# A change to a kernel

A Trainium2 kernel in raw Bass. Each change is traced through the code before it is run; then its result is given, and at the end why.

## The inputs

From the reference program:

~~~python
D_MODEL = 1024
BATCH = 1
SEQ = 128
DEPTH = 2
DEC_BATCH = 1
DEC_SEQ = 512
PAST_LEN = 256
GRID_W = 64
MLA_HEADS = D_MODEL // 128
MLA_NOPE = 64
MLA_ROPE = 32
MLA_V = 64
MLA_Q_RANK = 384
MLA_KV_RANK = 256
ROPE_BASE = 10000.0
Q_BLOCK = 128
HG_HEADS = D_MODEL // 256
HG_DK = 64
HG_DV = 64
HG_CHUNK = 16
HG_Z_CLIP = 60.0
MASK_NEG = -1e30
RW_HEADS = D_MODEL // 256
RW_HD = 64
RW_W_RANK = 64
RW_A_RANK = 64
RW_G_RANK = 128
RW_GN_EPS = 64e-5
N_EXPERTS = 16
EXPERT_FF = 1024
EC_FACTOR = 2
MLA_WIDTH = MLA_HEADS * MLA_V
HG_KW = HG_HEADS * HG_DK
HG_WIDTH = HG_HEADS * HG_DV
RW_WIDTH = RW_HEADS * RW_HD
MIX_WIDTH = MLA_WIDTH + HG_WIDTH + RW_WIDTH
MLA_COLS = MLA_Q_RANK + MLA_KV_RANK + MLA_ROPE
HG_COLS = 3 * HG_KW + 2 * HG_WIDTH
RW_COLS = 3 * RW_WIDTH + 2 * RW_W_RANK + 2 * RW_A_RANK + RW_G_RANK
IN_COLS = MLA_COLS + HG_COLS + RW_COLS
DEEPNORM_ALPHA = (2 * DEPTH) ** 0.25
DEEPNORM_BETA = (8 * DEPTH) ** -0.25
LN_EPS = 1e-5
RMS_EPS = 1e-6
~~~

The reference program's inputs, by name, type and shape:

~~~text
x_prompt: float32 [1, 128, 1024]
x_sample: float32 [1, 512, 1024]
cache_ckv: float32 [1, 2, 256, 256]
cache_krope: float32 [1, 2, 256, 32]
state_hgrn: float32 [1, 2, 2, 4, 64, 64]
state_rwkv: float32 [1, 2, 2, 4, 64, 64]
c: float32 [1, 1024]
c_ctx: float32 [1024]
ada_w: float32 [2, 1024, 6144]
ada_b: float32 [2, 6144]
w_in: float32 [2, 1024, 3104]
mla_q_norm: float32 [2, 384]
mla_w_uq: float32 [2, 384, 768]
mla_kv_norm: float32 [2, 256]
mla_w_ukv: float32 [2, 256, 1024]
hg_lb_logits: float32 [2, 2, 256]
hg_norm: float32 [2, 256]
rw_mu: float32 [2, 2, 1152]
rw_w0: float32 [2, 2, 256]
rw_w2: float32 [2, 2, 64, 256]
rw_a0: float32 [2, 2, 256]
rw_a2: float32 [2, 2, 64, 256]
rw_g2: float32 [2, 128, 256]
rw_k_k: float32 [2, 256]
rw_k_a: float32 [2, 256]
rw_r_k: float32 [2, 256]
rw_gn_w: float32 [2, 256]
rw_gn_b: float32 [2, 256]
w_out: float32 [2, 1024, 1024]
ln_g: float32 [2, 2, 1024]
ln_b: float32 [2, 2, 1024]
router: float32 [2, 1024, 16]
ex_w1: float32 [2, 16, 1024, 1024]
ex_w3: float32 [2, 16, 1024, 1024]
ex_w2: float32 [2, 16, 1024, 1024]
~~~

## The kernel

This version passes the check below. Parts that the changes do not touch are left out, as marked.

~~~python
from contextlib import ExitStack
import numpy as np
import concourse.bass as bass
from concourse import mybir
F32 = mybir.dt.float32
U32 = mybir.dt.uint32
ALU = mybir.AluOpType
ACT = mybir.ActivationFunctionType
AX = mybir.AxisListType.X
P = 128
DEPTH, DM, NPR, NSM = 2, 1024, 128, 512
NTOK = NPR + NSM
# ... lines 13 to 20 left out
HH, HD = 4, 64
HG0 = MLA_COLS
RW0 = HG0 + 5 * HH * HD
NRW = 9
NE, FF = 16, 1024
CAPS, CAPP = 2 * NSM // NE, 2 * NPR // NE
CAP = CAPS + CAPP
WIDE = 96
ORDER = (((0, CAPS, 0, 1), (CAPS, CAP, CAPS, 0)), ((0, CAPS, WIDE - CAPS, 1), (CAPS, CAP, 0, 0)))
C = 64
NCH = NTOK // C
# ... lines 32 to 35 left out
PAD = NTOK + 3
TOKC = MLA_COLS + HH * HD
HGT = 6
WRING = 6
def pad_at(n):
    return n + 1 + (n >= NPR)
# ... lines 42 to 88 left out
PC = {}
# ... lines 90 to 92 left out
    PC[_name] = _n
    _n += _w
NPC = _n
def layout(i):
    f = lambda n: np.asarray(i[n])
    cols = lambda a: a.reshape(DEPTH, -1, P).transpose(0, 2, 1)
# ... lines 99 to 132 left out
class Chain:
    def __init__(self, eng, sem, at=0):
        self.eng, self.sem, self.n = eng, sem, at
    def add(self, ins):
        self.n += 1
        ins.then_inc(self.sem, 1)
        return self.n
    def join(self):
        self.eng.wait_ge(self.sem, self.n)
    def link(self, ins):
        self.add(ins)
        self.join()
def program(nc, d, o, taps=(), depth=DEPTH, stop=99):
    ctx = ExitStack()
    used = []
    with ctx:
# ... lines 149 to 168 left out
        pcol = sb("pcol_sb", [P, NPC])
        prow = sb("prow_sb", [P, 3, 256])
        eps = sb("eps_sb", [P, 3])
        arena = sb("arena", [P, ARENA])
# ... lines 173 to 175 left out
        def part(at, *shape, rows=P, dt=F32):
            n = int(np.prod(shape))
            v = arena[0:rows, at:at + n]
            if dt != F32:
                v = v.bitcast(dt)
            if len(shape) > 1:
                names = "abcdef"[:len(shape)]
                v = v.rearrange(f"p ({' '.join(names)}) -> p {' '.join(names)}", **dict(zip(names, shape)))
            return v, at + n
        hT, a0 = part(0, KD, NTOK)
        mixT = hT
        hgT, a1 = part(a0, HGT, NTOK)
        rwT, a2 = part(a1, NRW, PAD)
# ... lines 189 to 192 left out
        def chain(kind, eng):
            c = Chain(eng, chains[kind], count[kind])
            return c
        def done(kind, c):
            count[kind] = c.n
        S = {n: sem(n) for n in ("ld_const", "tap", "st_y")}
# ... lines 199 to 258 left out
        e.scT, e.lball, e.lb, e.oml, e.modc, e.pcol = scT, lball, lb, oml, modc, pcol
        e.prow, e.eps, e.ps, e.mod_d, e.h2_d, e.part = prow, eps, ps, mod_d, h2_d, part
        e.hT, e.mixT, e.hgT, e.rwT, e.tok, e.gT, e.a0 = hT, mixT, hgT, rwT, tok, gT, a0
        e.a1, e.a2, e.FREE, e.chains, e.count, e.chain = a1, a2, FREE, chains, count, chain
        e.done = done
# ... lines 264 to 299 left out
def phase_modulation(e):
    nc, d, l, S = e.nc, e.d, e.l, e.S
# ... lines 302 to 308 left out
    with nc.Block() as block:
        @block.sync
        def _(sp):
# ... lines 312 to 318 left out
            sp.dma_start(e.pcol[:, :], d["pcol"][l]).then_inc(S["ld_par"], 16)
# ... lines 320 to 357 left out
def phase_project(e):
    nc, d, l, S, ps = e.nc, e.d, e.l, e.S, e.ps
# ... lines 360 to 367 left out
    with nc.Block() as block:
# ... lines 369 to 402 left out
        def place(n):
            kind, a, b = groups[n]
            if kind == "T":
                c0, c1 = (NPR, NTOK) if b else (0, NPR)
                if a < HGT:
                    dst = e.hgT[:, a, c0:c1]
                elif a < HGT + NRW:
                    dst = e.rwT[:, a - HGT, pad_at(c0):pad_at(c0) + c1 - c0]
                else:
                    dst = e.gT[:, a - HGT - NRW, c0:c1]
# ... lines 413 to 417 left out
        def _(act):
            for n in range(0, len(groups), 2):
                act.wait_ge(S["pj_ps"], n + 1)
                kind, a, b = groups[n]
                if kind == "x":
                    g = 1 if a else 0
                    for k in range(4):
                        kk = 4 * b + k
                        i = nc.scalar.activation(e.hT[:, kk, a * P:(a + 1) * P], ps[:, n % 8, k * P:(k + 1) * P], ACT.Identity,
                                                 bias=e.modc[:, g, 0, kk:kk + 1], scale=e.modc[:, g, 1, kk:kk + 1])
                else:
                    dst, src = place(n)
                    i = nc.scalar.activation(dst, src, ACT.Copy)
                i.then_inc(S["pj_act"], 1)
        @block.vector
        def _(dve):
            v = e.chain("dve", dve)
            for col in (0, pad_at(NPR) - 1, PAD - 1):
                v.add(nc.vector.memset(e.rwT[:, :, col:col + 1], 0.0))
# ... lines 437 to 449 left out
            e.done("dve", v)
ATTENTION_SEMS = (
    "st_cache", "ld_mla", "q_norm", "kv_norm", "rms", "tq_ps", "tq_ev", "tk_ps", "tk_ev", "v_ps", "v_ev", "krot_ps",
    "k_rope0", "k_rope", "qk_ps", "qk_free", "sc_ps", "sc_neg", "sc_exp", "pt_ps", "pt_sb", "pv_ps", "pv_o", "mo_ps",
    "mo_ev",
)
def phase_attention(e):
    nc, d, o, l, S, ps, tok = e.nc, e.d, e.o, e.l, e.S, e.ps, e.tok
    NKEY = NTOK + PAST
# ... lines 459 to 462 left out
    cqT, z = e.part(z, 3, NTOK)
# ... lines 464 to 466 left out
    QT, z = e.part(z, 2, NTOK, rows=QK)
    Kh, z = e.part(z, 2, NKEY, rows=QK)
# ... lines 469 to 471 left out
    negm, z = e.part(z, NH * TILES)
    rsum, z = e.part(z, NH * TILES)
    rinv, z = e.part(z, NH * TILES)
    assert z <= ARENA
# ... lines 476 to 481 stand in the diff
    proj = ("q_grid", "rot", "q_ctx", "k_grid", "k_rest")
    with nc.Block() as block:
        @block.sync
        def _(sp):
# ... lines 486 to 494 left out
        def head_product(pe, h, g):
# ... lines 496 to 502 left out
            if kind in ("q_grid", "q_ctx"):
                c0, c1 = (NPR, NTOK) if kind == "q_grid" else (0, NPR)
# ... lines 505 to 507 left out
            elif kind == "rot":
                i = nc.tensor.matmul(ps[NOPE:QK, 7, :], e.rot[NOPE:QK, :], QT[NOPE:QK, b, NPR:NTOK], start=True, stop=True)
            else:
                c0, c1 = (NPR + PAST, NKEY) if kind == "k_grid" else (0, NPR + PAST)
# ... lines 512 to 515 left out
        def keys(t):
            return (0, NPR) if t == 0 else (NPR, NKEY)
        @block.tensor
        def _(pe):
# ... lines 520 to 547 left out
            nc.tensor.matmul(ps[NOPE:QK, 6, :], e.rot[NOPE:QK, :], Kh[NOPE:QK, 0, NPR + PAST:], start=True, stop=True
# ... lines 549 to 553 left out
            def scores(i):
                h, t = units[i]
                if t == 0:
                    pe.wait_ge(S["qk_free"], 5 * (h + 1))
                    pe.wait_ge(S["k_rope"], 1)
# ... lines 559 to 581 left out
            for i, (h, t) in enumerate(units):
# ... lines 583 to 586 left out
                if i == 1:
                    pe.wait_ge(S["k_rope"], 1)
# ... lines 589 to 608 left out
        def _(act):
            a = e.chain("act", act)
# ... lines 611 to 614 left out
            a.add(nc.scalar.activation(st[:, 0:TILES], st[:, 0:TILES], ACT.Sqrt, bias=e.eps[:, 0:1], scale=1.0 / QR))
            nc.scalar.activation(st[:, TILES:], st[:, TILES:], ACT.Sqrt, bias=e.eps[:, 0:1], scale=1.0 / KVR).then_inc(S["rms"], 1)
            for t in range(TILES):
                act.wait_ge(S["tq_ps"], t + 1)
                for k in range(3):
                    m = nc.scalar.activation(cqT[:, k, t * P:(t + 1) * P], ps[:, 2 * (t % 4), k * P:(k + 1) * P], ACT.Copy,
                                             scale=e.pcol[:, PC["qn"] + k:PC["qn"] + k + 1])
                m.then_inc(S["tq_ev"], 1)
            for t in range(KT):
                act.wait_ge(S["v_ps"], t + 1)
                nc.scalar.activation(V[:, t, :], ps[:, t % 4, :], ACT.Copy).then_inc(S["v_ev"], 1)
            def head_evacuate(h, g):
# ... lines 627 to 630 left out
                if kind[0] == "q":
                    c0, c1 = (NPR, NTOK) if kind == "q_grid" else (0, NPR)
                    m = nc.scalar.activation(QT[:, b, c0:c1], ps[0:QK, 7, 0:c1 - c0], ACT.Copy)
                else:
                    c0, c1 = (NPR + PAST, NKEY) if kind == "k_grid" else (0, NPR + PAST)
                    m = nc.scalar.activation(Kh[0:NOPE, b, c0:c1], ps[0:NOPE, 7, 0:c1 - c0], ACT.Copy)
                m.then_inc(S["qk_free"], 1)
            def exponent(i):
# ... lines 639 to 644 left out
                nc.scalar.activation(pr[:, i % 2, 0:c1 - c0], sc[:, 0:c1 - c0], ACT.Exp, bias=negm[:, i:i + 1], scale=SCALE,
# ... lines 646 to 654 left out
            for t in range(TILES):
                act.wait_ge(S["mo_ps"], t + 1)
                nc.scalar.activation(e.mixT[:, 0:4, t * P:(t + 1) * P], ps[:, t % 4, :].rearrange("p (k n) -> p k n", k=4),
                                     ACT.Copy).then_inc(S["mo_ev"], 1)
            e.done("act", a)
        @block.gpsimd
# ... lines 661 to 666 stand in the diff
            dve.wait_ge(S["rms"], 1)
            v.link(nc.vector.reciprocal(st[:, :], st[:, :]))
            for t in range(TILES):
                nc.vector.tensor_scalar(tok[:, t, 0:QR], tok[:, t, 0:QR], st[:, t:t + 1], None, ALU.mult).then_inc(S["q_norm"], 1)
            for t in range(TILES):
                nc.vector.scalar_tensor_tensor(tok[:, t, QR:QR + KVR], tok[:, t, QR:QR + KVR], st[:, TILES + t:TILES + t + 1],
                                               e.prow[:, 0, :], ALU.mult, ALU.mult).then_inc(S["kv_norm"], 1)
            for t in range(KT):
                dve.wait_ge(S["tk_ps"], t + 1)
                at = 0 if t == 0 else (NPR + PAST + (t - 1) * P if t < TILES else NPR + (t - TILES) * P)
# ... lines 677 to 679 left out
            g0 = NPR + PAST
            v.join()
# ... lines 682 to 685 left out
            def rotate(h):
# ... lines 687 to 692 left out
                v.link(nc.vector.tensor_tensor(QT[NOPE:QK, b, NPR:NTOK], QT[NOPE:QK, b, NPR:NTOK], e.rope[NOPE:QK, 0, :], ALU.mult))
                nc.vector.tensor_tensor(QT[NOPE:QK, b, NPR:NTOK], QT[NOPE:QK, b, NPR:NTOK], r1, ALU.add).then_inc(S["qk_free"], 1)
# ... lines 695 to 724 left out
            e.done("dve", v)
HGRN_SEMS = (
    "st_state", "ld_hg", "hg_mask", "hg_zero", "hg_s0", "hg_q", "hg_z", "hg_e", "hg_prep", "hg_kl0", "lv0", "lv1", "at_ps", "at_sb",
    "oh_ps", "ou_sb", "kr_ps", "kr_sb", "kv_ps", "st_new", "hg_state", "hg_g", "hg_o", "hg_sq", "hg_ss", "hg_rt", "hg_on",
)
def phase_hgrn(e):
    nc, d, o, l, S, ps, tok = e.nc, e.d, e.o, e.l, e.S, e.ps, e.tok
# ... lines 732 to 734 left out
    qz = e.mixT[:, 4:8, :].rearrange("p (a b) n -> p a b n", a=2)
    oT = tok[:, :, 0:2 * P].rearrange("p t (a n) -> p t a n", a=2)
    vcol = MLA_COLS
    kT, z = e.part(e.FREE, 4, NTOK)
# ... lines 739 to 745 stand in the diff
        v, z = e.part(z, 2, P); Rb.append(v)
        v, z = e.part(z, 2, P); KRt.append(v)
        v, z = e.part(z, 2, 2, 2, HD); Sst.append(v)
    Sfin, z = e.part(z, 2, 2, HD)
# ... lines 750 to 752 left out
    assert z <= ARENA, z
    sq = kT[:, 0:2, :].rearrange("p a n -> p (a n)").rearrange("p (t a n) -> p t a n", t=TILES, a=2)
    rs = kT[:, 2:4, :]
    og = am[:, 0, 0:2 * NTOK].rearrange("p (a n) -> p a n", a=2)
    units = [(0, 0), (0, 1), (1, 0), (4, 1), (2, 0), (3, 1), (3, 0), (2, 1), (4, 0), (1, 1)]
    U = len(units)
    last = ((4, 0), (1, 1))
    NG = 5
# ... lines 761 to 767 stand in the diff
        c.add(eng.tensor_copy(Pd, f[:, 2 * dr:2 * dr + 2, cols]))
        c.link(eng.memset(Rd, 1.0))
        yield
        near, far = (0, 1) if dr == 0 else (1, 0)
        for j in range(LV):
            h = 1 << j
            n = P // (2 * h)
            for a in range(2):
                c.add(eng.tensor_tensor(
                    QL[dr][:, j, a].rearrange("p b (n h) -> p b n h", h=h),
                    qz[:, a, :, cols].rearrange("p b (n s h) -> p b n s h", s=2, h=h)[:, :, :, far, :],
                    halves(Pd, h, far)[:, a:a + 1].to_broadcast([P, 2, n, h]), ALU.mult))
                yield
            if j:
                c.add(eng.tensor_tensor(halves(KL[dr][:, j - 1], h, near), halves(k, h, near), halves(Rd, h, near), ALU.mult))
                yield
            c.join()
            edge = h - 1 if dr == 0 else 0
            c.link(eng.tensor_tensor(halves(Rd, h, near), halves(Rd, h, near),
                                     halves(Pd, h, far)[:, :, :, edge:edge + 1].to_broadcast([P, 2, n, h]), ALU.mult))
            yield
# ... lines 789 to 800 stand in the diff
    with nc.Block() as block:
        @block.sync
        def _(sp):
            e.clear_last(sp)
            sp.dma_start(hgf, d["hgf"]).then_inc(S["hg_mask"], 16)
            sp.wait_ge(S["hg_s0"], 1)
            for dr in range(2):
                for b in range(2):
                    sp.dma_start(Sst[dr][b * HD:(b + 1) * HD, 1, :, b, :],
# ... lines 810 to 816 left out
        def _(act):
            a = e.chain("act", act)
            for i, (c0, c1) in enumerate(parts):
                act.wait_ge(S["hg_z"], i + 1)
                a.add(nc.scalar.activation(kT[:, :, c0:c1], f[:, :, c0:c1], ACT.Sigmoid, scale=-1.0))
                a.join()
# ... lines 823 to 828 left out
                a.join()
                nc.scalar.activation(q[:, :, c0:c1], q[:, :, c0:c1], ACT.Silu).then_inc(S["hg_q"], 1)
            for u, (t, dr) in enumerate(units):
                if (t, dr) in last:
                    continue
                act.wait_ge(S["kr_ps"], u + 1)
                if u >= 2:
                    act.wait_ge(S["kv_ps"], u - 1)
                nc.scalar.activation(KRt[dr], ps[:, 7, 0:2 * P].rearrange("p (a b) -> p a b", a=2), ACT.Copy
# ... lines 838 to 841 left out
            for p in range(2):
                act.wait_ge(S["hg_ss"], p + 1)
                nc.scalar.activation(rs[:, p, :], ps[:, 2 * p:2 * p + 2, :].rearrange("p a b -> p (a b)")[:, 0:NTOK], ACT.Sqrt,
                                     bias=e.eps[:, 0:1], scale=1.0 / HD).then_inc(S["hg_rt"], 1)
            e.done("act", a)
        @block.gpsimd
        def _(pool):
            c = e.chain("pool", pool)
# ... lines 850 to 852 left out
            c.join()
            k = 0
            for u, (t, dr) in enumerate(units):
                if dr == 0:
                    continue
                if k < 2:
                    pool.wait_ge(S["hg_prep"], k + 1)
# ... lines 860 to 866 stand in the diff
                pool.wait_ge(S["lv1"], k)
            e.done("pool", c)
        @block.tensor
        def _(pe):
            def scores(u):
                t, dr = units[u]
                cols = slice(t * P, (t + 1) * P)
                def level(hp, j, dst):
                    nc_k = kT[:, 2 * dr + hp, cols] if j == 1 else KL[dr][:, j - 2, hp, :]
                    return nc.tensor.matmul(dst, nc_k, QL[dr][:, j - 1, hp].rearrange("p b n -> p (b n)"), start=True, stop=True)
                pe.wait_ge(S[f"lv{dr}"], u // 2 + 1)
                for g in range(NG):
                    if u:
                        pe.wait_ge(S["at_sb"], NG * (u - 1) + g + 1)
                    if g < 4:
                        two = ps[:, g, :].rearrange("p (b n) -> p b n", b=2)
                        if g % 2 == 0:
                            nc.tensor.matmul(two[:, :, 0:P], kT[:, 2 * dr + g // 2, cols], qz[:, g // 2, :, cols], start=True, stop=True)
# ... lines 885 to 889 left out
                    else:
                        for hp in range(2):
                            m = level(hp, LV, ps[:, g, hp * P:(hp + 1) * P])
                    m.then_inc(S["at_ps"], 1)
            def out(u):
# ... lines 895 to 898 left out
                if t:
                    if k == 1:
                        pe.wait_ge(S["ld_hg"], 64)
                    else:
                        pe.wait_ge(S["st_new"], u - 1)
# ... lines 904 to 910 stand in the diff
                        r = slice(b * HD, (b + 1) * HD)
                        h = 2 * hp + b
                        vals = tok[:, t, vcol + h * HD:vcol + (h + 1) * HD]
                        at = 2 * hp * 512 + b * 256
                        nc.tensor.matmul(whole[r], vals, am[:, u % 2, at:at + P], start=t == 0, stop=False)
                        for j in range(1, LV + 1):
                            hf = 1 << (j - 1)
                            at = (2 * hp * 512 + b * 256 + P + (j - 1) * HP if j <= 2 else
                                  (2 * hp + 1) * 512 + b * 256 + (j - 3) * HP if j < LV else 4 * 512 + h * HP)
                            m = nc.tensor.matmul(whole[r].rearrange("p (n s h) -> p n s h", s=2, h=hf)[:, :, 1 - dr, :], vals,
                                                 am[:, u % 2, at:at + HP], start=False, stop=j == LV)
                m.then_inc(S["oh_ps"], 1)
            for u, (t, dr) in enumerate(units):
                scores(u)
                if (t, dr) not in last:
# ... lines 926 to 929 left out
                    m.then_inc(S["kr_ps"], 1)
                if u:
                    out(u - 1)
                if (t, dr) not in last:
                    pe.wait_ge(S["kr_sb"], u + 1)
                    for hh in range(HH):
# ... lines 936 to 946 left out
        def _(dve):
            v = e.chain("dve", dve)
            for c0, c1 in parts:
                nc.vector.tensor_scalar(f[:, :, c0:c1], f[:, :, c0:c1], 60.0, -60.0, ALU.min, ALU.max).then_inc(S["hg_z"], 1)
                if c0 == 0:
                    for dr in range(2):
                        v.add(nc.vector.memset(Sst[dr], 0.0))
                    v.join()
                    dve.sem_inc(S["hg_s0"], 1)
            def prepare(i):
# ... lines 957 to 960 left out
                    v.add(nc.vector.tensor_scalar(kT[:, c, c0:c1], kT[:, c, c0:c1], e.oml[:, c:c + 1], None, ALU.mult))
                v.join()
                dve.sem_inc(S["hg_prep"], 1)
            def run_levels(u):
                if u < 4:
# ... lines 966 to 972 stand in the diff
            def collect(u):
                t, dr = units[u]
                dve.wait_ge(S["oh_ps"], u + 1)
                src = ps[:, 5 + u % 2, 0:2 * P].rearrange("p (a n) -> p a n", a=2)
# ... lines 977 to 981 left out
            def state(u):
# ... lines 983 to 987 left out
                if t == 0:
                    v.link(nc.vector.tensor_copy(Sfin[:, dr], src))
                    dve.sem_inc(S["hg_state"], 1)
                else:
                    dve.wait_ge(S["ld_hg"], 64)
                    for a in range(2):
                        for b in range(2):
                            r = slice(b * HD, (b + 1) * HD)
                            v.add(nc.vector.scalar_tensor_tensor(Sst[dr][r, (k + 1) % 2, a, b], Sst[dr][r, k % 2, a, b],
                                                                 Ft[r, u, a:a + 1], src[r, a], ALU.mult, ALU.add))
                    v.join()
                dve.sem_inc(S["st_new"], 1)
# ... lines 1000 to 1005 left out
            for u, (t, dr) in enumerate(units):
                for g in range(NG):
                    dve.wait_ge(S["at_ps"], NG * u + g + 1)
                    if g == 0 and u >= 2:
                        dve.wait_ge(S["oh_ps"], u - 1)
# ... lines 1011 to 1029 left out
            dve.sem_inc(S["hg_o"], 1)
            dve.wait_ge(S["hg_g"], 1)
            tiled = lambda a: a.rearrange("p (t n) -> p t n", t=TILES)
            for p in range(2):
                v.add(nc.vector.scalar_tensor_tensor(tiled(og[:, p, :]), tiled(e.gT[:, p, :]), e.pcol[:, PC["hn"] + p:PC["hn"] + p + 1],
                                                     oT[:, :, p, :], ALU.mult, ALU.mult))
            for p in range(2):
                dve.wait_ge(S["hg_rt"], p + 1)
                v.link(nc.vector.reciprocal(rs[:, p, :], rs[:, p, :]))
# ... lines 1039 to 1045 stand in the diff
    "ro_ev", "dxy_ps", "ls", "m_sb", "mt_ps", "mt_sb", "xy", "xy1",
)
def phase_rwkv(e):
    nc, d, o, l, S, ps = e.nc, e.d, e.o, e.l, e.S, e.ps
    R = slice(0, NTOK)
    HI, LO = slice(C, P), slice(0, C)
# ... lines 1052 to 1060 stand in the diff
    KBt, z = e.part(z, 2, 4, P)
    RH, z = e.part(z, HH, HD)
    Sm, z = e.part(z, 4, 2, HD)
    Sn, z = e.part(z, 4, 2, HD)
    S0, z = e.part(z, 4, HD)
# ... lines 1066 to 1068 left out
    Yst, z = e.part(z, 2, TILES, HH, P)
    sq, _ = e.part(yst0, NCH * HH * HD, rows=C)
    Ms, z1 = e.part(e.a0, 2, HH, P)
    Mj, z1 = e.part(z1, 2, 2, HH, P)
    assert z1 <= e.a1
# ... lines 1074 to 1087 stand in the diff
    g2, z = e.part(z, HH * HD)
    assert z <= ARENA, z
    cut = ((NPR, NTOK), (0, NPR))
    DECAY = -float(np.exp(-0.5))
    steps = [(0, 1), (1, 0)] + [(2 + i, NCH - 1 - i) for i in range(NCH - 2)]
    NS = len(steps)
    LVC = 5
    def blockrow(c):
        return slice(C * (c % 2), C * (c % 2) + C)
    first = (True, False) + (True,) * 4 + (False,) * 4
    pc = e.pcol
    def col(name, i):
        return pc[:, PC[name] + i:PC[name] + i + 1]
    def ck(c):
        return slice(C * c, C * c + C)
    def by_chunk(a):
        return a.rearrange("p (c t) -> p c t", t=C)
    lora = [(w, dr, pair, i) for w in range(2) for dr in range(2) for pair in range(2) for i in range(2)]
    with nc.Block() as block:
        @block.sync
        def _(sp):
            e.clear_last(sp)
            sp.dma_start(wwa, d["w_wa"][l]).then_inc(S["ld_rw"], 16)
            sp.dma_start(g2, d["w_g2"][l]).then_inc(S["ld_rw"], 16)
            sp.dma_start(S0, d["s_rw"][l].rearrange("d a p v -> p (d a) v")).then_inc(S["ld_rw"], 16)
            sp.wait_ge(S["rw_fin"], 1)
            for dr in range(2):
                for par in range(2):
                    sp.dma_start(o["n_rw"][0, l, dr].rearrange("(a b) v k -> b v a k", a=2)[par],
                                 So[par * HD:(par + 1) * HD, 2 * dr:2 * dr + 2, par * HD:(par + 1) * HD]).then_inc(S["st_rw"], 16)
            sp.wait_ge(S["st_rw"], 64)
# ... lines 1119 to 1131 stand in the diff
                nc.scalar.activation(T[:, p, R], kk[:, p, R], ACT.Square).then_inc(S["rw_ksq"], 1)
            for n, (w, dr, pair, i) in enumerate(lora):
                act.wait_ge(S["lo_ps"], n + 1)
                c0, c1 = cut[i]
                dst = by_chunk(AR[:, 2 * dr + pair, 0, c0:c1]) if w == 0 else KB[:, 2 * dr + pair, c0 // C:c1 // C, 1, :]
                nc.scalar.activation(dst, by_chunk(ps[:, n % 4 * 2 + dr, 0:c1 - c0]), ACT.Sigmoid, bias=col("a0" if w else "w0", 2 * dr + pair)
                                     ).then_inc(S["lo_ev"], 1)
            a.add(nc.scalar.activation(F[:, 8, R], F[:, 8, R], ACT.Sigmoid))
            for n in range(NCH // 2):
                act.wait_ge(S["vt_ps"], n + 1)
                nc.scalar.activation(Vc[:, 2 * n:2 * n + 2, :], ps[LO, 2 * (n % 2), :].rearrange("p (a b) -> p a b", a=2), ACT.Copy
                                     ).then_inc(S["vt_ev"], 1)
# ... lines 1144 to 1146 left out
            for dp in range(4):
                act.wait_ge(S["rw_E"], dp + 1)
                nc.scalar.activation(T[:, 2, R], T[:, 0, R], ACT.Exp, scale=-1.0).then_inc(S["rw_ex"], 1)
# ... lines 1150 to 1154 left out
            for t in range(TILES):
                for ln in range(2):
# ... lines 1157 to 1159 left out
                    nc.scalar.activation(Ms[:, ln], ps[:, 6 + ln, :].rearrange("p (a b) -> p a b", a=HH), ACT.Copy
                                         ).then_inc(S["mt_sb"], 1)
                for j in range(LVC):
                    for ln in range(2):
                        act.wait_ge(S["t1_ps"], (LVC * t + j) * 2 + ln + 1)
                        nc.scalar.activation(T1[:, ln], ps[:, 4 + ln, :].rearrange("p (a b) -> p a b", a=HH), ACT.Copy
                                             ).then_inc(S["t1_sb"], 1)
            for s in range(-1, NS):
                if s >= 0:
                    for dr in range(2):
                        act.wait_ge(S["u_ps"], 2 * s + dr + 1)
                        nc.scalar.activation(VU[HI, s % 2, 4 * dr:4 * dr + 4], ps[HI, 5 + dr, 0:4 * HD].rearrange("p (a b) -> p a b", a=4),
                                             ACT.Copy, scale=-1.0).then_inc(S["u_sb"], 1)
                if s + 1 < NS:
                    act.wait_ge(S["kb_ps"], s + 2)
                    nc.scalar.activation(KBt[:, (s + 1) % 2], ps[:, 4, :].rearrange("p (a b) -> p a b", a=4), ACT.Copy
                                         ).then_inc(S["kb_sb"], 1)
            act.wait_ge(S["fin_ps"], 1)
            nc.scalar.activation(So.rearrange("p a b -> p (a b)"), ps[:, 6, :], ACT.Copy).then_inc(S["rw_fin"], 1)
            act.wait_ge(S["gn_c"], 1)
            nc.scalar.activation(sq, ys.rearrange("p a b -> p (a b)"), ACT.Square).then_inc(S["gn_sq"], 1)
            act.wait_ge(S["gn_var"], 1)
            nc.scalar.activation(rs, rs, ACT.Sqrt, bias=e.eps[LO, 2:3], scale=1.0 / HD).then_inc(S["gn_rt"], 1)
            for k in range(2):
                act.wait_ge(S["ro_ps"], k + 1)
                nc.scalar.activation(e.mixT[:, 6 + k, :], ps[:, 2 * k:2 * k + 2, :].rearrange("p a b -> p (a b)")[:, 0:NTOK],
                                     ACT.Copy).then_inc(S["ro_ev"], 1)
            e.done("act", a)
        @block.gpsimd
        def _(pool):
            c = e.chain("pool", pool)
            for dp in range(4):
                dr, p = divmod(dp, 2)
                if dp == 0:
                    pool.wait_ge(S["lo_ev"], len(lora))
                    pool.wait_ge(S["rw_kn"], 2)
                c.link(nc.gpsimd.tensor_scalar(by_chunk(T[:, 1, R]), KB[:, dp, :, 1, :], -1.0, col("ka", p), ALU.add, ALU.mult))
                c.link(nc.gpsimd.tensor_scalar(T[:, 1, R], T[:, 1, R], 1.0, None, ALU.add))
                c.link(nc.gpsimd.tensor_tensor(KB[:, dp, :, 0, :], by_chunk(T[:, 1, R]), by_chunk(F[:, 2 + p, R]), ALU.mult))
                if dr == 0:
                    c.link(nc.gpsimd.tensor_copy(by_chunk(F[:, 6 + p, R]), KB[:, dp, :, 0, :]))
                else:
                    c.link(nc.gpsimd.tensor_tensor(by_chunk(F[:, 6 + p, R]), by_chunk(F[:, 6 + p, R]), KB[:, dp, :, 0, :], ALU.add))
                nc.gpsimd.tensor_tensor(KB[:, dp, :, 1, :], KB[:, dp, :, 1, :], by_chunk(kk[:, p, R]), ALU.mult).then_inc(S["rw_kd"], 1)
                pool.wait_ge(S["rw_kd"], dp + 1)
            for p in range(2):
                c.link(nc.gpsimd.tensor_tensor(F[:, 6 + p, R], F[:, 6 + p, R], F[:, p, R], ALU.mult))
                nc.gpsimd.tensor_scalar(F[:, 6 + p, R], F[:, 6 + p, R], col("rk", p), None, ALU.mult).then_inc(S["rw_bon"], 1)
# ... lines 1208 to 1217 left out
            for t in range(TILES):
                for ln in range(2):
# ... lines 1220 to 1224 left out
                    pool.sem_inc(S["xy1"], 1)
# ... lines 1226 to 1229 left out
            pool.wait_ge(S["vt_ev"], NCH // 2)
# ... lines 1231 to 1240 left out
        def _(pe):
            pe.wait_ge(S["ld_rw"], 48)
            pe.wait_ge(S["rw_th"], 1)
            for n, (w, dr, pair, i) in enumerate(lora):
                if n >= 4:
                    pe.wait_ge(S["lo_ev"], n - 3)
                c0, c1 = cut[i]
                r = slice(C * dr, C * dr + C)
                nc.tensor.matmul(ps[:, n % 4 * 2 + dr, 0:c1 - c0], wwa[r, w, pair * P:(pair + 1) * P], F[r, 6 + w, c0:c1],
                                 start=True, stop=True).then_inc(S["lo_ps"], 1)
            pe.wait_ge(S["lo_ev"], len(lora))
            for n in range(NCH // 2):
                if n >= 2:
                    pe.wait_ge(S["vt_ev"], n - 1)
# ... lines 1255 to 1258 left out
                m.then_inc(S["vt_ps"], 1)
            for p in range(2):
                pe.wait_ge(S["rw_ksq"], p + 1)
                for i, (c0, c1) in enumerate(cut):
                    m = nc.tensor.matmul(ps[:, 4 + 2 * p + i, 0:c1 - c0], e.blk[:, :], T[:, p, c0:c1], start=True, stop=True)
                    m.then_inc(S["kn_ps"], 1)
# ... lines 1265 to 1304 left out
            def matrices(s):
# ... lines 1306 to 1309 left out
                for par in range(2):
                    for dp in range(4):
                        r, c = slice(HD * par, HD * par + HD), chunks[dp // 2]
                        m = nc.tensor.matmul(ps[:, par, dp * P:(dp + 1) * P], KB[r, dp, c].rearrange("p a b -> p (a b)"),
                                             AR[r, dp, :, ck(c)], start=True, stop=True)
                    m.then_inc(S["m_ps"], 1)
                for dp in range(4):
                    m = nc.tensor.transpose(ps[:, 4, dp * P:(dp + 1) * P], KB[:, dp, chunks[dp // 2]].rearrange("p a b -> p (a b)"),
                                            e.ident[:, :])
                m.then_inc(S["kb_ps"], 1)
            def with_state(dst, dp, c, w, s):
                nc.tensor.matmul(dst, AR[:, dp, w, ck(c)], Sm[:, dp].rearrange("p a b -> p (a b)"), start=True, stop=False,
                                 skip_group_check=True)
                for par in range(2):
                    u = 2 * dp + par
                    m = nc.tensor.matmul(dst[:, par * HD:(par + 1) * HD], M[:, s % 2, u, w * C:(w + 1) * C], VU[:, s % 2, u, :],
# ... lines 1326 to 1328 left out
            for s, chunks in enumerate(steps):
# ... lines 1330 to 1339 left out
                for dr in range(2):
                    c = chunks[dr]
                    for h in range(HH):
# ... lines 1343 to 1362 left out
            for c in range(NCH):
                for p in range(2):
                    m = nc.tensor.matmul(ps[LO, 7, c * HH + 2 * p:c * HH + 2 * p + 2], F[:, 6 + p, ck(c)], e.blk[:, 0:P:C],
                                         start=True, stop=True)
            m.then_inc(S["bo_ps"], 1)
            for c in range(NCH):
                m = nc.tensor.matmul(ps[LO, c // 2, (c % 2) * 256:(c % 2 + 1) * 256], F[:, 8, ck(c)], g2, start=True, stop=True)
            m.then_inc(S["ga_ps"], 1)
            pe.wait_ge(S["rw_out"], 1)
            for k in range(2):
                for c in range(NCH):
                    m = nc.tensor.transpose(ps[:, 2 * k + c // 8, (c % 8) * C:(c % 8 + 1) * C], ys[:, c, k * P:(k + 1) * P],
                                            e.ident[LO, LO])
                m.then_inc(S["ro_ps"], 1)
# ... lines 1377 to 1400 stand in the diff
                dve.wait_ge(S["kn_ps"], 2 * p + 2)
                for i, (c0, c1) in enumerate(cut):
                    m = nc.vector.tensor_scalar(T[:, p, c0:c1], ps[:, 4 + 2 * p + i, 0:c1 - c0], 1e-12, None, ALU.max)
                    if i == 0:
                        v.link(m)
                m.then_inc(S["rw_kmax"], 1)
            for p in range(2):
                dve.wait_ge(S["rw_krt"], p + 1)
                v.link(nc.vector.reciprocal(T[:, p, R], T[:, p, R]))
                dve.wait_ge(S["rw_k0"], p + 1)
                nc.vector.tensor_tensor(kk[:, p, R], kk[:, p, R], T[:, p, R], ALU.mult).then_inc(S["rw_kn"], 1)
            dve.wait_ge(S["rw_kn"], 2)
            dve.wait_ge(S["lo_ev"], len(lora))
            for dp in range(4):
# ... lines 1415 to 1423 left out
                m0, e0 = (C // 2 - 1, C - 1) if dr == 0 else (C // 2, 0)
# ... lines 1425 to 1428 left out
                v.link(nc.vector.tensor_tensor(g, g, per(mid).to_broadcast([P, NCH, C]), ALU.subtract))
# ... lines 1430 to 1433 left out
                for w in range(2):
                    v.add(nc.vector.tensor_tensor(KB[:, dp, :, w, :], KB[:, dp, :, w, :], by_chunk(T[:, 2, R]), ALU.mult))
                dve.wait_ge(S["rw_ex"], 3 * dp + 2)
                v.add(nc.vector.tensor_tensor(AR[:, dp, 1, R], AR[:, dp, 1, R], F[:, p, R], ALU.mult))
# ... lines 1438 to 1440 left out
                dve.sem_inc(S["rw_pre"], 1)
            v.link(nc.vector.tensor_tensor(G, end, mid, ALU.subtract))
            for dst, src, rows in ((slice(0, 1), slice(1, 2), (0, 2)), (slice(2, NCH - 1), slice(3, NCH), (0, 2)),
                                   (slice(1, 2), slice(0, 1), (2, 4)), (slice(3, NCH), slice(2, NCH - 1), (2, 4))):
                q = slice(*rows)
                v.link(nc.vector.tensor_tensor(G[:, q, dst], G[:, q, dst], mid[:, q, src], ALU.add))
            dve.sem_inc(S["rw_G0"], 1)
# ... lines 1448 to 1451 left out
            dve.wait_ge(S["ld_rw"], 48)
            for par, r in enumerate((LO, HI)):
                v.add(nc.vector.tensor_copy(Gb[r, :, :, par:par + 1], G[r].rearrange("p a (c o) -> p a c o", o=1)))
                for dr, c in ((0, 2), (1, NCH - 1)):
                    v.add(nc.vector.tensor_tensor(S0b[r, 2 * dr:2 * dr + 2, par, :], S0[r, 2 * dr:2 * dr + 2, :],
                                                  mid[r, 2 * dr:2 * dr + 2, c:c + 1].to_broadcast([C, 2, HD]), ALU.mult))
            v.join()
            dve.sem_inc(S["sm"], 1)
            dve.wait_ge(S["rw_bon"], 2)
            for t in range(TILES):
                for ln in range(2):
# ... lines 1463 to 1468 left out
                    v.join()
                    dve.sem_inc(S["ls"], 1)
                for j in range(LVC):
                    for ln in range(2):
                        dve.wait_ge(S["dxy_ps"], (LVC * t + j) * 2 + ln + 1)
                        if j < LVC - 1:
                            v.add(nc.vector.tensor_tensor(X[:, ln], X[:, ln], ps[:, 2 * ln, :].rearrange("p (a b) -> p a b", a=HH),
# ... lines 1476 to 1478 left out
                        dve.sem_inc(S["xy"], 1)
# ... lines 1480 to 1487 left out
            for s, chunks in enumerate(steps):
# ... lines 1489 to 1501 left out
                if s == 1:
                    v.link(nc.vector.tensor_copy(Sm, S0b))
                    dve.sem_inc(S["rw_sfin"], 1)
                dve.sem_inc(S["sm"], 1)
# ... lines 1506 to 1513 left out
                dve.sem_inc(S["y_ev"], 1)
# ... lines 1515 to 1520 left out
            dve.sem_inc(S["gn_c"], 1)
            dve.wait_ge(S["gn_sq"], 1)
            v.link(nc.vector.reduce_sum(rs, sq.rearrange("p (n v) -> p n v", v=HD), AX))
            dve.sem_inc(S["gn_var"], 1)
# ... lines 1525 to 1537 left out
            dve.sem_inc(S["rw_out"], 1)
            e.done("dve", v)
def norm_steps(e, pre, src, brow, gb, y, st, src_ready, src_sem):
    nc, S, x = e.nc, e.S, e.x
    def vector(dve, v):
        dve.wait_ge(S[pre + "ld"], 32)
        for t in range(TILES):
# ... lines 1545 to 1553 left out
            if src_sem:
                dve.sem_inc(S[src_sem], 1)
# ... lines 1556 to 1560 left out
            dve.sem_inc(S[pre + "var"], 1)
# ... lines 1562 to 1564 left out
            dve.sem_inc(S[pre + "nm"], 1)
# ... lines 1566 to 1578 left out
    def loads(sp, which):
# ... lines 1580 to 1586 left out
        sp.sem_inc(S[pre + "ld"], 32)
# ... lines 1588 to 1592 left out
    nc, d, l, S, ps = e.nc, e.d, e.l, e.S, e.ps
# ... lines 1594 to 1682 left out
def phase_route(e):
    nc, d, l, S, ps = e.nc, e.d, e.l, e.S, e.ps
# ... lines 1685 to 1697 left out
    with nc.Block() as block:
# ... lines 1699 to 1744 left out
        def _(dve):
# ... lines 1746 to 1760 left out
            dve.sem_inc(S["lg_c"], 1)
# ... lines 1762 to 1765 left out
            dve.sem_inc(S["aff"], 1)
# ... lines 1767 to 1776 left out
            dve.sem_inc(S["top"], 1)
# ... lines 1778 to 1793 left out
def phase_experts(e):
    nc, d, l, S, ps = e.nc, e.d, e.l, e.S, e.ps
# ... lines 1796 to 1800 left out
    rows = (hA[:, :, 0:CAP], hB)
    blocks = [(t, h) for t in range(1, TILES) for h in range(2)] + [(0, 0), (0, 1)]
    with nc.Block() as block:
# ... lines 1804 to 1818 left out
        def _(pool):
            with pool.Fori(0, NI) as i:
                for b in range(2):
                    pool.wait_ge(S["xe_used"], i * 2 + (b + 1))
                    pool.sem_inc(S["turn"], 1)
                    nc.gpsimd.tensor_copy(ic[:, b:b + 1], iu[:, bass.ds(i * 2 + b, 1)]).then_inc(S["ic"], 1)
                    pool.wait_ge(S["ic"], i * 2 + (b + 1))
                    pool.sem_inc(S["turn"], 1)
# ... lines 1827 to 1888 left out
        def _(act):
            with act.Fori(0, NI) as i:
                for b in range(2):
# ... lines 1892 to 1901 left out
                    nc.scalar.activation(yC[b * 32:b * 32 + CAPP, :], yes[c0:c0 + CAPP, :], ACT.Copy).then_inc(S["yc_sb"], 1)
                    nc.scalar.activation(yP[p0:p0 + CAPS, :], yes[p0:p0 + CAPS, :], ACT.Copy).then_inc(S["ye_sb"], 1)
        @block.vector
        def _(dve):
# ... lines 1906 to 1910 left out
            for name, n in (("ye_sb", 2), ("g_sb", 1), ("sc_ev", 2), ("he", 2), ("xe_used", 2)):
                dve.sem_inc(S[name], n)
            def tokens(b, at):
# ... lines 1914 to 1921 left out
                dve.sem_inc(S["xe_used"], 1)
# ... lines 1923 to 1927 left out
                dve.sem_inc(S["xt_sb"], 1)
            def add(i):
                for k, (t, h) in enumerate(blocks):
                    dve.wait_ge(S["sp_ps"], i * 10 + (k + 1))
                    nc.vector.tensor_tensor(yacc[:, t, h * 512:(h + 1) * 512], yacc[:, t, h * 512:(h + 1) * 512], ps[:, 6 + h, :],
                                            ALU.add).then_inc(S["sc_ev"], 1)
# ... lines 1934 to 1957 left out
    nc, S = e.nc, e.S
# ... lines 1959 to 2003 left out
~~~

## The check

Each version is built for the chip and then run in the instruction-level simulator with its race detector on. The run must end, and the outputs must be finite and agree with the reference within bounds. A version can fail by a data race, a semaphore race, a deadlock, NaN or inf, wrong values, a read of memory that it has not written, or a refusal by the build. The simulator fills memory that was never written with NaN and refuses most reads of bytes that still belong to an earlier tile. The race detector takes semaphore waits and drains, with what follows from them, as order. Queue order serves between TensorE's matmuls and transposes, except in the row-tile case below; on another engine it does not order a compute instruction's write after an earlier compute instruction's read, whatever the distance. It also counts as data races, when nothing orders them, two engines on one PSUM bank and 32-partition quadrant, reads included; two matmuls from different row tiles of one tiling mode into one bank and quadrant; and two Pool instructions in which different Q7 cores both read or both write the same 16 partitions, the cores being counted from each operand's start partition. A wait on an engine's compute instruction covers its earlier compute instructions. Most reads of SBUF or PSUM bytes last written under another tensor's name are refused, padding included.

## Change 1, to the kernel above

~~~diff
--- before.py
+++ after.py
@@ -476,6 +476,7 @@
     rt = pT[NOPE:QK].rearrange("p a b -> p (a b)")
     units = [(h, t) for h in range(NH) for t in range(TILES)]
     U = len(units)
+    om, z = e.part(z, NRW)
     r1, z = e.part(z, NSM)
     assert z <= ARENA, z
     r1 = r1[NOPE:QK]
@@ -661,6 +662,21 @@
         def _(pool):
             pool.wait_ge(S["k_rope0"], 1)
             nc.gpsimd.tensor_copy(Kh[NOPE:QK, 1, :], Kh[NOPE:QK, 0, :]).then_inc(S["k_rope"], 1)
+            pool.wait_ge(S["k_rope"], 1)
+            c = e.chain("pool", pool)
+            mu = [e.pcol[:, PC[n]:PC[n] + NRW] for n in ("mu0", "mu1")]
+            c.link(nc.gpsimd.tensor_tensor(om, mu[0], mu[1], ALU.add))
+            c.link(nc.gpsimd.tensor_scalar(om, om, -1.0, 1.0, ALU.mult, ALU.add))
+            for n in range(NRW):
+                for by, scale in ((0, om), (-1, mu[0]), (1, mu[1])):
+                    for c0, c1 in ((0, NPR), (NPR, NTOK)):
+                        q0 = pad_at(c0) + by
+                        c.add(nc.gpsimd.tensor_scalar(e.mixT[:, 5 + by, c0:c1], e.rwT[:, n, q0:q0 + c1 - c0], scale[:, n:n + 1], None,
+                                                      ALU.mult))
+                c.join()
+                c.link(nc.gpsimd.tensor_tensor(e.mixT[:, 5, :], e.mixT[:, 5, :], e.mixT[:, 4, :], ALU.add))
+                c.link(nc.gpsimd.tensor_tensor(e.rwT[:, n, 0:NTOK], e.mixT[:, 5, :], e.mixT[:, 6, :], ALU.add))
+            e.done("pool", c)
         @block.vector
         def _(dve):
             v = e.chain("dve", dve)
@@ -739,7 +755,7 @@
     QL, QF, KL, KR, Pb, Rb, KRt, Sst = [], [], [], [], [], [], [], []
     for _ in range(2):
         v, z = e.part(z, LV, 2, 2, HP); QL.append(v)
-        v, z = e.part(z, 2, P); QF.append(v)
+        v, z = e.part(z, 2, 2, P); QF.append(v)
         v, z = e.part(z, LV - 1, 2, P); KL.append(v)
         v, z = e.part(z, 2, P); KR.append(v)
         v, z = e.part(z, 2, P); Pb.append(v)
@@ -761,7 +777,7 @@
     parts = ((0, P), (P, NTOK))
     def halves(a, h, s):
         return a.rearrange("p a (n s h) -> p a n s h", s=2, h=h)[:, :, :, s, :]
-    def levels(eng, c, u, tile_free):
+    def levels(eng, c, u):
         t, dr = units[u]
         cols = slice(t * P, (t + 1) * P)
         Pd, Rd, k = Pb[dr], Rb[dr], kT[:, 2 * dr:2 * dr + 2, cols]
@@ -789,12 +805,15 @@
             c.link(eng.tensor_tensor(halves(Pd, h, far), halves(Pd, h, far),
                                      halves(Pd, h, near)[:, :, :, edge:edge + 1].to_broadcast([P, 2, n, h]), ALU.mult))
             yield
-        tile_free()
         end = P - 1 if dr == 0 else 0
         c.add(eng.tensor_copy(Ft[:, u, :], Pd[:, :, end:end + 1].rearrange("p a b -> p (a b)")))
+        if u >= 2:
+            eng.wait_ge(S["kr_ps"], u - 1)
         c.add(eng.tensor_tensor(KR[dr], k, Rd, ALU.mult))
         yield
-        c.link(eng.tensor_tensor(QF[dr], q[:, :, cols], Pd, ALU.mult))
+        if u >= 4:
+            eng.wait_ge(S["oh_ps"], u - 3)
+        c.link(eng.tensor_tensor(QF[dr][:, u // 2 % 2], q[:, :, cols], Pd, ALU.mult))
     def bank(g):
         w = 512 if g < 4 else 256
         return ps[:, g, 0:w], slice(512 * g, 512 * g + w)
@@ -860,7 +879,7 @@
                     pool.wait_ge(S["hg_q"], k + 1)
                 if k:
                     pool.wait_ge(S["at_ps"], NG * (u - 1))
-                for _ in levels(nc.gpsimd, c, u, lambda: pool.wait_ge(S["oh_ps"], u - 1) if k else None):
+                for _ in levels(nc.gpsimd, c, u):
                     pass
                 k += 1
                 nc.gpsimd.memset(Rb[1][:, 0, 0:1], 1.0).then_inc(S["lv1"], 1)
@@ -904,7 +923,7 @@
                 for hp in range(2):
                     whole = ps[:, 5 + u % 2, hp * P:(hp + 1) * P]
                     if t:
-                        nc.tensor.matmul(whole, Sst[dr][:, k % 2, hp].rearrange("p b v -> p (b v)"), QF[dr][:, hp, :],
+                        nc.tensor.matmul(whole, Sst[dr][:, k % 2, hp].rearrange("p b v -> p (b v)"), QF[dr][:, k % 2, hp, :],
                                          start=True, stop=False)
                     pe.wait_ge(S["at_sb"], NG * (u + 1))
                     for b in range(2):
@@ -966,7 +985,7 @@
                     dve.wait_ge(S["hg_q"], u // 2 + 1)
                 if u == 0:
                     dve.wait_ge(S["hg_kl0"], 1)
-                for _ in levels(nc.vector, v, u, lambda: dve.wait_ge(S["oh_ps"], u - 1) if u else None):
+                for _ in levels(nc.vector, v, u):
                     yield
                 nc.vector.memset(Rb[0][:, 0, 0:1], 1.0).then_inc(S["lv0"], 1)
                 dve.wait_ge(S["lv0"], u // 2 + 1)
@@ -1039,7 +1058,7 @@
                 nc.vector.tensor_tensor(e.mixT[:, 4 + p, :], og[:, p, :], rs[:, p, :], ALU.mult).then_inc(S["hg_on"], 1)
             e.done("dve", v)
 RWKV_SEMS = (
-    "ld_rw", "rw_om", "rw_f0", "rw_feat", "rw_th", "rw_k0", "rw_ksq", "lo_ps", "lo_ev", "vt_ps", "vt_ev", "kn_ps",
+    "ld_rw", "rw_th", "rw_k0", "rw_ksq", "lo_ps", "lo_ev", "vt_ps", "vt_ev", "kn_ps",
     "rw_kmax", "rw_krt", "rw_kn", "rw_kd", "rw_bon", "rw_E", "rw_ex", "rw_pre", "rw_G0", "rw_G", "m_ps", "l_ps",
     "kb_ps", "kb_sb", "mj", "t1_ps", "t1_sb", "sm", "vz", "rh_ps", "rh_sb", "u_ps", "u_sb", "rs_ps", "y_ps", "y_ev",
     "rw_sfin", "fin_ps", "rw_fin", "st_rw", "gn_c", "gn_sq", "gn_var", "gn_rt", "bo_ps", "ga_ps", "rw_out", "ro_ps",
@@ -1052,9 +1071,8 @@
     kk, z = e.part(e.a0, 2, NTOK)
     T, z = e.part(z, 3, NTOK)
     assert z <= e.a1
-    KB, z = e.part(e.a1, 4, NCH, 2, C)
-    assert z <= e.a2
-    F, z = e.part(e.a2, NRW, NTOK)
+    F = e.rwT[:, :, 0:NTOK]
+    KB, z = e.part(e.a2, 4, NCH, 2, C)
     AR, z = e.part(z, 4, 2, NTOK)
     Vc, z = e.part(z, NCH, HH * HD, rows=C)
     VU, z = e.part(z, 2, 8, HD)
@@ -1074,14 +1092,14 @@
     M, z1 = e.part(e.a0, 2, 8, P)
     So, z1 = e.part(z1, 4, P)
     assert z1 <= e.a1
-    X, z1 = e.part(e.a2, 2, HH, P)
+    X, z1 = e.part(e.a1, 2, HH, P)
     T1, z1 = e.part(z1, 2, HH, P)
-    ys, _ = e.part(e.a2, NCH, HH * HD, rows=C)
+    ys, z1 = e.part(e.a1, NCH, HH * HD, rows=C)
+    assert z1 <= e.a1 + 4 * PAD
     mid, z = e.part(z, 4, NCH)
     end, z = e.part(z, 4, NCH)
     G, z = e.part(z, 4, NCH)
     Gb, z = e.part(z, 4, NCH, 2)
-    om, z = e.part(z, NRW)
     mu, z = e.part(z, NCH * HH, rows=C)
     rs, z = e.part(z, NCH * HH, rows=C)
     wwa, z = e.part(z, 2, HH * HD)
@@ -1119,13 +1137,6 @@
         @block.scalar
         def _(act):
             a = e.chain("act", act)
-            act.wait_ge(S["rw_om"], 1)
-            for c in range(NRW):
-                for c0, c1 in cut:
-                    q0 = pad_at(c0)
-                    nc.scalar.activation(F[:, c, c0:c1], e.rwT[:, c, q0:q0 + c1 - c0], ACT.Copy, scale=om[:, c:c + 1]
-                                         ).then_inc(S["rw_f0"], 1)
-            act.wait_ge(S["rw_feat"], 1)
             nc.scalar.activation(F[:, 6, R], F[:, 6, R], ACT.Tanh).then_inc(S["rw_th"], 1)
             for p in range(2):
                 act.wait_ge(S["rw_k0"], p + 1)
@@ -1377,24 +1388,6 @@
         @block.vector
         def _(dve):
             v = e.chain("dve", dve)
-            mu0, mu1 = (pc[:, PC[n]:PC[n] + NRW] for n in ("mu0", "mu1"))
-            v.link(nc.vector.tensor_tensor(om, mu0, mu1, ALU.add))
-            nc.vector.tensor_scalar(om, om, -1.0, 1.0, ALU.mult, ALU.add).then_inc(S["rw_om"], 1)
-            for c in range(NRW):
-                dve.wait_ge(S["rw_f0"], 2 * (c + 1))
-                for c0, c1 in cut:
-                    q0 = pad_at(c0) - 1
-                    v.add(nc.vector.scalar_tensor_tensor(F[:, c, c0:c1], e.rwT[:, c, q0:q0 + c1 - c0], col("mu0", c), F[:, c, c0:c1],
-                                                         ALU.mult, ALU.add))
-            v.join()
-            for c in range(NRW):
-                for c0, c1 in cut:
-                    q0 = pad_at(c0) + 1
-                    v.add(nc.vector.scalar_tensor_tensor(F[:, c, c0:c1], e.rwT[:, c, q0:q0 + c1 - c0], col("mu1", c), F[:, c, c0:c1],
-                                                         ALU.mult, ALU.add))
-            v.join()
-            dve.sem_inc(S["rw_feat"], 1)
-            dve.wait_ge(S["rw_feat"], 1)
             for p in range(2):
                 nc.vector.tensor_scalar(kk[:, p, R], F[:, 2 + p, R], col("kk", p), None, ALU.mult).then_inc(S["rw_k0"], 1)
             for p in range(2):
~~~

### Trace

1. Hunks in order.
- Attention allocation: a new `om` of 9 columns sits before `r1`.
- Attention Pool: own wait on `k_rope`, a pool chain, the token mix of `rwT` in place, scratch in `mixT[:, 4:7]`.
- HGRN: `QF` goes from [2, P] to [2, 2, P].
- `levels`: `tile_free` goes; waits on `kr_ps` at `u - 1` and on `oh_ps` at `u - 3` come in; the `QF` slot is `u // 2 % 2`. Both callers and the matmul operand in `out` follow.
- RWKV: `rw_om`, `rw_f0` and `rw_feat` go; `F` becomes a view of `rwT`; `KB` moves to `e.a2`; `X`, `T1` and `ys` move to `e.a1`; `om` goes; the ACT and DVE mix loops go.

2. Attention `om`. `om, z = e.part(z, NRW)` takes 9 words and `r1` follows from the returned z, so the two are disjoint. Growth is 36 bytes under `assert z <= ARENA, z`. The total cannot be formed because `ARENA` and the first allocations are left out.

3. Do the Pool copy and the mix collide across Q7 cores? The copy starts at partition 64, so core 0 serves 64-79 there, while a full-height operation gives 64-79 to core 4. The Trainium skill's GPSIMD page says consecutive Pool instructions are no barrier between cores. The added `pool.wait_ge(S["k_rope"], 1)` waits for the copy's own increment before the first mix instruction, so this pair is ordered. The value 1 has a single source, Pool. Later mix instructions all start at partition 0, so each core keeps its own partitions.

4. Coefficients. The first link writes mu0+mu1 into `om`, the second turns it into 1-(mu0+mu1). Each is joined before the next reads. `mu[0]` and `mu[1]` are slices of `pcol`, loaded in the modulation phase, an earlier block. The [P,1] fp32 scalars and SBUF operands are legal on Pool.

5. Indices of the mix. `pad_at(0)` = 1 and `pad_at(128)` = 130.
- by=0 reads 1..128 and 130..641.
- by=-1 reads 0..127 and 129..640.
- by=+1 reads 2..129 and 131..642.
- Columns 0, 129 and 642 are the zeroed pads: the projection block memsets 0, `pad_at(NPR) - 1` = 129 and `PAD - 1` = 642. PAD is 643, so nothing runs outside.
- Scratch: by=-1 goes to chunk 4, by=0 to 5, by=+1 to 6, each over columns 0:128 and 128:640.
- Coefficients match the removed code: mu0 for the left neighbour, mu1 for the right.

6. Is the in-place write too early? For n=0 six products are added, then `c.join()` waits for all six. The first sum reads chunks 5 and 4 and is linked. The second writes `rwT[:, 0, 0:NTOK]`, whose readers are the joined products. n=1 overwrites chunks 4-6 only after that link. n=4 and n=8 behave alike, each touching only its own row of `rwT`. Each row's pads are read before being overwritten, and the next layer's projection memsets them again. The chain grows by 2 + 9·8 = 74, stored by `e.done`.

7. Does anything else in attention touch `mixT[:, 4:7]`? `mixT` is `hT`, consumed by projection in an earlier block. The printed ACT write is `e.mixT[:, 0:4, ...]`, disjoint from 4:7. The starting z of attention's scratch is left out, so overlap with that scratch cannot be excluded line by line. Nothing printed puts any there. HGRN's `qz` takes 4:8 in a later block.

8. `QF` slots. `units` alternates dr with u, so `u // 2` is the per-direction index. u=2 writes slot 1, u=4 slot 0, u=6 slot 1, u=8 slot 0. `out` reads `k % 2`, and k is assigned in left-out lines. The printed `if k == 1: pe.wait_ge(S["ld_hg"], 64)` goes with initial states loaded into slot 1 of `Sst`, needed first at u=2 and 3. That fits k = u // 2. Indexing [:, slot] leaves [P, 2, P], the shape of the product. Size grows by 2·256 words, 2048 bytes per partition, under an assertion whose total cannot be formed.

9. Is `QF` overwritten while TensorE reads it? The slot for u was last used by u-4. `out(u-4)` raises `oh_ps` to u-3, which is the value waited for: u=4 waits 1, u=6 waits 3, u=9 waits 6. The increment is on the last matmul of `out`. The TensorE page of the Trainium skill says matmuls complete in program order, so the earlier read is over.

10. Is `KR` safe with the weaker wait? `KR[dr]` from u-2 is read by the block ending `m.then_inc(S["kr_ps"], 1)`; its body is left out, but the next step consumes `KRt`, filled by ACT after `kr_ps`. u=2 waits 1, u=8 waits 7, u=9 waits 8. Units 0 to 7 increment, eight in all, so 8 is reached.

11. Did `tile_free` order anything else? `Ft[:, u, :]` is separate per unit. `QL` and `KL` writes come before the old call and keep their `at_ps` guards. `am` keeps its explicit `dve.wait_ge(S["oh_ps"], u - 1)`. `Sst` in `state(u)` overwrites the slot `out(u-2)` read; the state product of u is issued on TensorE after `out(u-1)`, so waiting on it covers that, though the wait itself is left out. `Pd` and `Rd` are read by chained instructions, and the final `c.link` joins before the `Rb` memset. This closes without the old wait.

12. Could the new waits deadlock? For u=4 the old wait needed `out(2)`. The new ones need the transposes of unit 2 and `out(0)`, both earlier in TensorE's queue. At u=9 transposes of 7 and `out(5)` precede `out(7)`. Both waits stand no earlier than the old one, so no cycle is added.

13. RWKV layout. `F = e.rwT[:, :, 0:NTOK]` has row stride 643; printed uses take one chunk at a time, so `by_chunk` splits contiguous tokens. `KB` takes 4·10·2·64 = 5120 words at `a2`, where `F` took 5760, so later allocations shrink. Attention and HGRN are finished with that area at block boundaries.

14. Overlays on the new `F`. `X` and `T1` end at `a1` + 2048; `ys` ends at `a1` + 2560, and chunk 4 starts at 4·643 = 2572. They cover only chunks 0-3, as before (4·640 = 2560). The printed `dve.wait_ge(S["rw_bon"], 2)` precedes the X loops and covers Pool's last reads of chunks 0 and 1. V, bonus and gate chunks 4-8 are untouched. `KB` lies under none of them.

15. Removed waits. ACT's Tanh on chunk 6 and DVE's `kk` product on chunks 2 and 3 read values Pool finished and joined two blocks earlier. TensorE still waits for `rw_th`; chunk 7 needs no activation and is final. The three semaphores have no printed user left.

16. Weighing. No fault follows from the printed lines. The riskiest new access is the in-place write of `rwT`, closed by `c.join()` before the sums; next is `QF`, closed by `eng.wait_ge(S["oh_ps"], u - 3)`. What remains open is the 2 KiB of HGRN growth and attention's unseen scratch base. The forecast is that the version passes.

Verdict before the run: it passes the check (chance of passing: 85 in 100).

### Result

The version passed the check.

## Why change 1 passed

A near version failed with a data race:

~~~text
RaceCondition: Single-core race (core 0)
WRITE(arena) without proper synchronization with prior op READ(arena) which is PE instruction #1199, but this WRITE is only synchronized with PE instructions through #1198.
Prior Instruction I-3670 :  PE Matmult wait:S[st_new]>=1 out=[dt.float32@ps_set+3584:[[4096, 128], [1, 128]]] in=[dt.float32@ident_sb_set:[[128, 128], [1, 128]], dt.float32@arena_set+32443:[[40600, 128], [1, 128]]] start_tensor_calc=True stop_tensor_calc=True is_transpose=True tile_size=(128, 128) tile_position=(0, 0) 
[cut]
~~~

From that version to this one:

~~~diff
--- before.py
+++ after.py
@@ -779,7 +779,4 @@
         return a.rearrange("p a (n s h) -> p a n s h", s=2, h=h)[:, :, :, s, :]
     def levels(eng, c, u):
-        def read():
-            if u >= 4:
-                eng.wait_ge(S["oh_ps"], u - 3)
         t, dr = units[u]
         cols = slice(t * P, (t + 1) * P)
@@ -811,7 +808,10 @@
         end = P - 1 if dr == 0 else 0
         c.add(eng.tensor_copy(Ft[:, u, :], Pd[:, :, end:end + 1].rearrange("p a b -> p (a b)")))
+        if u >= 2:
+            eng.wait_ge(S["kr_ps"], u - 1)
         c.add(eng.tensor_tensor(KR[dr], k, Rd, ALU.mult))
         yield
-        read()
+        if u >= 4:
+            eng.wait_ge(S["oh_ps"], u - 3)
         c.link(eng.tensor_tensor(QF[dr][:, u // 2 % 2], q[:, :, cols], Pd, ALU.mult))
     def bank(g):
~~~

The easiest place to break is `KR[dr]`, a single buffer per direction. Unit u writes it again while TensorE may still be transposing unit u-2's copy. The old `tile_free` wait, `oh_ps` at u-1, needed `out(u-2)`, which TensorE issues after the transposes of u-1, so it covered this read too. With `QF` doubled the wait drops to `oh_ps` at u-3, and `if u >= 2: eng.wait_ge(S["kr_ps"], u - 1)` must take over.

The near version lacks exactly that line; its `oh_ps` wait is the same, wrapped in `read()`. Its message names a TensorE transpose reading `arena` into `ps_set+3584` = 7·512, bank 7, the bank from which ACT fills `KRt`. The writer is not named. Likely it is Pool's `KR[1]` product at u=3 against unit 1's first transpose: `wait:S[st_new]>=1` fits unit 1, and Pool's `at_ps` wait there is 5·2 = 10, which covers `scores(1)` but not the transposes after it. That fits order through #1198 and not #1199. The deciding rule comes from the check: semaphore waits and drains, with what follows from them, count as order, and a write after another engine's read of the same bytes needs such order, here a semaphore wait that covers the read.

Here u=3 waits for `kr_ps` 2, after unit 1's transposes. `QF` keeps its own guard: slot `u // 2 % 2` was last read by `out(u-4)`, which raises `oh_ps` to u-3.

On a chip. No chip run of this version is shown, and a pass in the simulator leaves that open.

The trace in hindsight. The forecast was right. Step 10 decided it: `kr_ps` at u-1 guards `KR`, whose reader fits the transpose in the near version's message; steps 9 and 12 add the `QF` slot and the absence of a cycle. Step 6 has a loosely worded side remark, "Each row's pads are read before being overwritten": the write covers columns 0 to 639, so pads 0 and 129 are overwritten but 642 is not. The forecast does not rest on it. The pass settles, for the simulator, the open doubts: HGRN's 2048 added bytes fit, and the mix scratch meets no unseen attention buffer harmfully. Step 8's `k`, step 10's transpose body and step 11's wait in `state` rested on left-out lines.

To carry over. When one wait placed before several writes is weakened because one buffer was doubled, list every other buffer it protected, here `KR`, and check that each still has a wait that reaches its last reader on the other engine.
